# A change to a kernel

A Trainium2 kernel in Tile. Each change is traced through the code before it is run; then its result is given, and at the end why.

## The inputs

From the reference program:

~~~python
D_MODEL = 1024
BATCH = 1
SEQ = 1024
DEPTH = 1
GRID_W = 64
CTX_LEN = 256
D_SSM = D_MODEL // 2
SSM_GROUP_CH = 16
SSM_GROUPS = D_SSM // SSM_GROUP_CH
SSM_STATE = 64
D_POOL = D_MODEL // 2
POOL_WINDOWS = (2, 4, 8, 16)
POOL_GROUP_CH = D_POOL // len(POOL_WINDOWS)
FFN_HIDDEN = ((8 * D_MODEL // 3 + 255) // 256) * 256
RMS_EPS = 1e-6
DT_MIN = 1e-3
DT_MAX = 1e-1
kernel_name = "hybrid_s5_pool_prefix_dit_block"
_drawn_inputs = setup_inputs
def setup_inputs(seed: int = 0) -> dict:
    key = jax.random.key(seed)
    ks = jax.random.split(key, 28)
    f32 = jnp.float32
    def nrm(k, shape, scale):
        return jax.random.normal(k, shape, f32) * scale
    G, P, CH = SSM_GROUPS, SSM_STATE, SSM_GROUP_CH
    n_idx = jnp.arange(P, dtype=f32)
    return {
        "x": nrm(ks[0], (BATCH, SEQ, D_MODEL), 1.0),
        "c": nrm(ks[1], (BATCH, D_MODEL), 1.0),
        "ctx": nrm(ks[2], (BATCH, CTX_LEN, D_MODEL), 1.0),
        "c_ctx": nrm(ks[3], (D_MODEL,), 1.0),
        "w_mod": nrm(ks[4], (DEPTH, D_MODEL, 6 * D_MODEL), 0.5 * D_MODEL ** -0.5),
        "b_mod": nrm(ks[5], (DEPTH, 6 * D_MODEL), 0.01),
        "norm1_g": 1.0 + nrm(ks[6], (DEPTH, D_MODEL), 0.05),
        "norm2_g": 1.0 + nrm(ks[7], (DEPTH, D_MODEL), 0.05),
        "w_in": nrm(ks[8], (DEPTH, D_MODEL, D_SSM + D_POOL + 2 * D_MODEL), D_MODEL ** -0.5),
        "s5_a_re": -0.5 + nrm(ks[9], (DEPTH, 2, G, P), 0.01),
        "s5_a_im": math.pi * n_idx + nrm(ks[10], (DEPTH, 2, G, P), 0.01),
        "s5_log_dt": jax.random.uniform(ks[11], (DEPTH, 2, G), f32, math.log(DT_MIN), math.log(DT_MAX)),
        "s5_b_re": nrm(ks[12], (DEPTH, 2, G, P, CH), (2 * CH) ** -0.5),
        "s5_b_im": nrm(ks[13], (DEPTH, 2, G, P, CH), (2 * CH) ** -0.5),
        "s5_c_re": nrm(ks[14], (DEPTH, 2, G, CH, P), (2 * P) ** -0.5),
        "s5_c_im": nrm(ks[15], (DEPTH, 2, G, CH, P), (2 * P) ** -0.5),
        "s5_d": nrm(ks[16], (DEPTH, D_SSM), 0.5),
        "w_glu": nrm(ks[17], (DEPTH, D_SSM, D_SSM), D_SSM ** -0.5),
        "b_glu": nrm(ks[18], (DEPTH, D_SSM), 0.01),
        "pool_w": nrm(ks[19], (DEPTH, len(POOL_WINDOWS), POOL_GROUP_CH, POOL_GROUP_CH), POOL_GROUP_CH ** -0.5),
        "pool_scale": 1.0 + nrm(ks[20], (DEPTH, D_POOL), 0.1),
        "w_branch_a": nrm(ks[21], (DEPTH, D_SSM, D_MODEL), D_SSM ** -0.5),
        "w_branch_b": nrm(ks[22], (DEPTH, D_POOL, D_MODEL), D_POOL ** -0.5),
        "w_out": nrm(ks[23], (DEPTH, D_MODEL, D_MODEL), D_MODEL ** -0.5),
        "w_ffn_in": nrm(ks[24], (DEPTH, D_MODEL, 2 * FFN_HIDDEN), D_MODEL ** -0.5),
        "w_ffn_out": nrm(ks[25], (DEPTH, FFN_HIDDEN, D_MODEL), FFN_HIDDEN ** -0.5),
        "final_norm_g": 1.0 + nrm(ks[26], (D_MODEL,), 0.05),
    }
def setup_inputs(seed=0):
    import zlib
    import numpy as np
    out = dict(_drawn_inputs(seed))
    spreads = {}
    factors = {'ctx': 64.0,
     'c_ctx': 64.0,
     'b_mod': 5.765,
     'norm1_g': 6.41,
     'norm2_g': 3.575,
     's5_a_re': 64.0,
     's5_a_im': 64.0,
     's5_log_dt': 64.0,
     's5_b_re': 64.0,
     's5_b_im': 64.0,
     's5_c_re': 64.0,
     's5_c_im': 64.0,
     'w_glu': 8.0,
     'b_glu': 64.0,
     'pool_scale': 3.741}
    for name, (base, spread) in spreads.items():
        noise = np.random.default_rng([zlib.crc32(name.encode()), seed]).standard_normal(out[name].shape)
        drawn = base * np.exp(spread * noise) if base else spread * noise
        out[name] = __import__('jax').numpy.asarray(drawn.astype(out[name].dtype))
    for name, factor in factors.items():
        out[name] = (out[name] * factor).astype(out[name].dtype)
    return out
~~~

## The kernel

This version passes the check below. Parts that the changes do not touch are left out, as marked.

~~~python
import math
from collections import deque
from contextlib import ExitStack
import numpy as np
import concourse.bass as bass
import concourse.tile as tile
from concourse import mybir
from concourse.masks import make_identity
F32 = mybir.dt.float32
F32R = mybir.dt.float32r
I32 = mybir.dt.int32
AF = mybir.ActivationFunctionType
OP = mybir.AluOpType
D = 1024
FFN = 2816
NB = FFN // 256
# ... lines 17 to 19 left out
def half_pi_parts():
    parts, rest = [], math.pi / 2
    for _ in range(4):
# ... lines 23 to 33 left out
    def scalar_tensor_tensor(self, o, a, s, b, op0, op1):
        def emit(engine):
            if engine.engine == mybir.EngineType.Pool:
                engine.tensor_scalar(o, a, s, None, op0=op0)
                engine.tensor_tensor(o, o, b, op=op1)
            else:
                engine.scalar_tensor_tensor(o, a, s, b, op0=op0, op1=op1)
        self.queue.append(emit)
class Weights:
    def __init__(self, kernel):
        self.K = kernel
        self.jobs, self.units, self.raw, self.left = [], [], {}, {}
        self.loaded = self.done = 0
        self.ready, self.extra, self.quick = deque(), (), ()
# ... lines 48 to 50 left out
        self.left[j] = len(units)
        return [(j, s, c) for s, c in units]
    def load(self):
        if self.loaded == len(self.jobs):
            return
        parts, k, ncol = self.jobs[self.loaded]
        raw = self.K.raw()
        v = raw[:, :len(parts) * k * ncol].rearrange("p (s k m) -> p s k m", s=len(parts), k=k)
        for s, src in enumerate(parts):
            self.K.nc.sync.dma_start(v[:, s], src)
        self.raw[self.loaded] = v
        self.loaded += 1
    def prep(self):
        if self.done == len(self.units):
            return
        K, nc = self.K, self.K.nc
        j, s, c = self.units[self.done]
        self.done += 1
        k = self.jobs[j][1]
        src = self.raw[j][:, s, :, c:c + 128]
        if k == 8:
            t = [K.wt(self.done - 1 in self.extra) for _ in range(2)]
        else:
            w = K.wt()
            t = [w[:, 0:512], w[:, 512:1024]]
        hi, lo = (x.rearrange("p (k m) -> p k m", k=k) for x in t)
        nc.scalar.activation(hi, src, AF.Copy)
        (nc.vector if self.done - 1 in self.quick else nc.gpsimd).tensor_tensor(lo, src, hi.bitcast(F32), op=OP.subtract)
        self.ready.append((hi, lo))
        self.left[j] -= 1
        if not self.left[j]:
            self.load()
    def take(self, ahead=1):
        if not self.ready:
            self.prep()
        w = self.ready.popleft()
        for _ in range(ahead - len(self.ready)):
            self.prep()
        return w
class FfnWeights:
# ... lines 91 to 105 stand in the diff
                c = i * FFN + m * 128
                self.K.nc.sync.dma_start(r[:, i * 1024:i * 1024 + 1024].rearrange("p (k m) -> p k m", k=8),
                                         w[:, c:c + 128].rearrange("(k p) m -> p k m", p=128))
            self.m[m] = {f"A{i + 1}{k + 1}": r[:, i * 1024 + k * 512:i * 1024 + k * 512 + 512]
                         for i in range(2) for k in range(2)}
    def prep(self):
        if not self.todo:
            return
        m, name = self.todo.popleft()
        K, nc, b = self.K, self.K.nc, self.m[m]
        def put(name, a, c, op, o=None):
            b[name] = K.tmp() if o is None else o
            nc.vector.tensor_tensor(b[name], b[a], b[c], op=op)
        if name == "S1":
            put("S1", "A21", "A22", OP.add)
        elif name == "S3":
            put("S3", "A11", "A21", OP.subtract, b["A21"])
        elif name == "S2":
            put("S2", "S1", "A11", OP.subtract)
        elif name == "S4":
            put("S4", "A12", "S2", OP.subtract)
        n = self.count
        self.count += 1
        w = K.wt() if self.extra is None or n % 7 < 5 else self.extra.tile([128, 1024], F32R, name="wtx", bufs=2)
        src, hi, lo = b[name], w[:, 0:512], w[:, 512:1024]
        nc.scalar.activation(hi, src, AF.Copy)
        nc.gpsimd.tensor_tensor(lo, src, hi.bitcast(F32), op=OP.subtract)
# ... lines 133 to 139 stand in the diff
        return self.ready.popleft()
class Kernel:
    def __init__(self, tc, es, ins, out):
        self.tc, self.nc, self.es, self.out = tc, tc.nc, es, out
        self.__dict__.update(ins)
        self.W = {}
    def pool(self, name, side="left", bufs=1, space=None):
        kw = {"space": space} if space is not None else {"side": side, "reuse_waits": "tile"}
        return self.tc.tile_pool(name=name, bufs=bufs, **kw)
    def tmp(self):
        return self.const.tile([128, 512], F32, name="tmp", bufs=3)
    def raw(self):
        return self.wp.tile([128, 2048], F32, name="raw", bufs=2)
    def wt(self, extra=False):
        return (self.xp if extra else self.wp).tile([128, 1024], F32R, name="wt", bufs=2 if extra else 5)
    def psum(self):
        return self.ps.tile([128, 512], F32, name="ps")
    def mm3(self, outs, wh, wl, acts, first, last):
        nc = self.nc
        for o, (ah, al) in zip(outs, acts):
            nc.tensor.matmul(o, wh, ah, start=first, stop=False)
        for o, (ah, al) in zip(outs, acts):
            nc.tensor.matmul(o, wh, al, start=False, stop=False)
        for o, (ah, al) in zip(outs, acts):
            nc.tensor.matmul(o, wl, ah, start=False, stop=last)
# ... lines 165 to 167 left out
        for i, ss in enumerate(cols):
            nc.vector.tensor_scalar(v[i], ss, 1.0 / D, EPS, op0=OP.mult, op1=OP.add)
        for i, ss in enumerate(cols):
# ... lines 171 to 173 left out
        for _ in range(3):
# ... lines 175 to 179 left out
    def rstd(self, pool, ss, n, tag, bufs=1, V=None):
        V = V or self.nc.vector
# ... lines 182 to 187 left out
        for _ in range(3):
# ... lines 189 to 195 left out
    def drain(self, n=None, engine=None):
        while self.queue and (n is None or n > 0):
            self.queue.popleft()(engine or self.nc.vector)
            if n is not None:
                n -= 1
    def run(self):
        tc, nc, es = self.tc, self.nc, self.es
        self.const = es.enter_context(self.pool("const"))
        self.wp = es.enter_context(self.pool("weights"))
        self.ps = es.enter_context(self.pool("ps", bufs=8, space=bass.MemoryType.PSUM))
        self.dram = es.enter_context(self.pool("scratch", space=bass.MemoryType.DRAM))
        es.enter_context(tc.manual_schedule())
        dr = self.dram
        self.uT = [dr.tile([128, 8, 160], F32, name=f"uT{m}") for m in range(4)]
        self.ETd = [[dr.tile([128, 8, 128], F32, name=f"ETd{m}{d}") for d in range(2)] for m in range(4)]
        self.Fd = [dr.tile([128, 2, 8, 128], F32, name=f"Fd{m}") for m in range(4)]
        self.Md = [dr.tile([128, 8, 2, 128], F32, name=f"Md{m}") for m in range(4)]
        self.yT = [dr.tile([128, 8, 128], F32, name=f"yT{m}") for m in range(4)]
        self.dT = [dr.tile([128, 1024], F32, name=f"dT{j}") for j in range(4)]
# ... lines 215 to 221 stand in the diff
        hs, par, bpar = ExitStack(), ExitStack(), ExitStack()
        self.par = par.enter_context(self.pool("par", side="right"))
        self.bpar = bpar.enter_context(self.pool("bpar", side="right"))
        self.startup(hs)
        self.input_proj()
        bpar.close()
        vs = ExitStack()
        self.vp = vs.enter_context(self.pool("v"))
        self.sp = vs.enter_context(self.pool("span"))
        self.section = {}
        eps = ExitStack()
# ... lines 233 to 235 left out
        eps.close()
        with self.pool("extra", side="right") as self.xp:
            W = self.W8
            n = W.done - len(W.ready)
            W.extra = (n + 2,)
# ... lines 241 to 243 left out
        with self.pool("fpool", side="right") as fp:
# ... lines 245 to 248 left out
            next(halves)
            for _ in side:
                pass
            for m in range(4):
                self.f_phase(fp, m, loads)
                if m == 1:
                    next(halves)
        par.close()
        vs.close()
        self.ap1 = es.enter_context(self.pool("acts1", side="right"))
        self.bp = es.enter_context(self.pool("bpool", side="right"))
        self.late_gates()
        hs.close()
        self.ap2 = es.enter_context(self.pool("acts2"))
        rows = ExitStack()
# ... lines 264 to 271 stand in the diff
        cols = lambda w, c, n: w[:, c:c + n].rearrange("(k p) m -> p k m", p=128)
        two = [(0, 0), (0, 128)]
        w_in = self.w_in[0]
        W.units += W.job([cols(w_in, 896, 128)], 8, 128, [(0, 0)])
        for c in list(range(0, 512, 256)) + list(range(2048, 3072, 256)) + list(range(1024, 2048, 256)):
            W.units += W.job([cols(w_in, c, 256)], 8, 256, two)
            if c == 1280:
                W.units += W.job([self.pool_w[0].rearrange("j c m -> c j m")], 4, 128, [(0, 0)])
        W.units += W.job([cols(self.w_glu[0], 0, 512)], 4, 512, [(0, i * 128) for i in range(4)])
        for c in range(0, D, 256):
            W.units += W.job([cols(w[0], c, 256) for w in (self.w_branch_b, self.w_branch_a)], 4, 256,
                             [(s, i) for i in (0, 128) for s in (0, 1)])
    def load_small(self, sp, i):
# ... lines 285 to 288 left out
        self.rows[i] = sp.tile([sum(n for _, n in srcs), 128], F32, name=f"rows{i}")
        at = 0
        for src, n in srcs:
            nc.sync.dma_start(self.rows[i][at:at + n, :], src.rearrange("(k p) -> k p", p=128))
            at += n
# ... lines 294 to 318 left out
    def columns(self, i):
        nc, rows = self.nc, self.rows[i]
        n, at = rows.shape[0], (0, 16, 72)[i]
# ... lines 322 to 334 left out
    def window_sizes(self, sp):
# ... lines 336 to 340 left out
        lo = sp.tile([128, 64], F32, name="plo")
# ... lines 342 to 347 left out
    def modulate(self, p, w, m, z, dst, sub=None):
        nc = self.nc
        tmp = self.tmp()
# ... lines 351 to 356 left out
    def startup(self, hs):
# ... lines 358 to 379 left out
        def split_slab(k):
            t = self.wt()
            hi, lo = t[:, 0:384], t[:, 384:768]
# ... lines 383 to 385 left out
        ss = sp.tile([128, 8], F32, name="ss")
        def squares(t, engine=None):
            if engine is None:
                nc.scalar.activation(self.h[1][:, 7], x3[:, t], AF.Square, accum_out=ss[:, t:t + 1])
            else:
                engine.scalar_tensor_tensor(self.h[1][:, 6], x3[:, t], 1.0, x3[:, t], op0=OP.mult, op1=OP.mult,
                                            accum_out=ss[:, t:t + 1])
        rs = {}
        def rstds(*ts):
            rs.update(zip(ts, self.rstds(sp, [ss[:, t:t + 1] for t in ts], f"r{ts[0]}")))
        def scale(t, engine):
# ... lines 397 to 401 left out
        rows = {}
        def mod_rows(kp):
            rows[kp] = sp.tile([128, 512], F32, name="mrow")
# ... lines 405 to 432 left out
        def mm(kt, q, js=(0, 1, 2)):
            wh, wl = slabs[kt]
            ah, al = (x[:, kt, q * 512:q * 512 + 512] for x in self.h)
            for i, (w, a) in enumerate(((wh, ah), (wl, ah), (wh, al))):
                for j in js:
                    nc.tensor.matmul(self.ub[j][q], w[:, j * 128:j * 128 + 128], a, start=(kt == 0 and i == 0),
                                     stop=(kt == 7 and i == 2))
# ... lines 440 to 443 left out
        self.rows = {}
# ... lines 445 to 592 left out
    def square_ctx(self, t):
        if t == 0:
            self.css = self.bpar.tile([128, 2, 2], F32, name="css")
        for q in range(2):
            self.nc.scalar.activation(self.h[1][:, 7, 0:512], self.xc[:, t, q * 512:q * 512 + 512], AF.Square,
                                      accum_out=self.css[:, q, t:t + 1])
    def scale_ctx(self):
        V, ss = Later(self.queue), self.css
# ... lines 601 to 604 left out
    def input_proj(self):
# ... lines 606 to 655 left out
        for m in range(4):
            ps = self.proj(hc, side)
# ... lines 658 to 668 left out
    def proj(self, hc=None, side=None, ahead=1):
        wh, wl = self.W8.take(ahead)
        ps = [self.psum() for _ in range(3 if hc else 2)]
# ... lines 672 to 680 left out
    def pool_diff(self, ep, j):
        nc = self.nc
        G = nc.gpsimd
        w = WINDOWS[j]
        ps = yield
        up = ep.tile([128, 80, 16], F32, name="up", bufs=2)
# ... lines 687 to 692 left out
        cur, lo, hi, width = up, 0, 80, 2
        while True:
# ... lines 695 to 698 left out
            cur, lo, hi = s, lo + a, hi - b
# ... lines 700 to 728 left out
    def s5_load_b(self):
        nc = self.nc
        self.nats = {}
        raw = self.raw()
# ... lines 733 to 738 left out
        raw = self.raw()
# ... lines 740 to 757 left out
        V = Later(self.queue)
# ... lines 759 to 762 left out
        V.tensor_tensor(own, own, br, op=OP.mult)
        V.tensor_tensor(exc, exc, bi, op=OP.mult)
        V.tensor_tensor(own, own, exc, op=OP.add)
# ... lines 766 to 770 left out
        V = Later(self.queue)
        self.own_exc = {k: par.tile([128, 2, 64, 16], F32, name=k + "parts") for k in "bc"}
        tmp = self.own_exc["c"].rearrange("p a q c -> p (a q c)")
# ... lines 774 to 783 left out
        def ts(a, s1, op0, s2=None, op1=None, o=None):
# ... lines 785 to 814 left out
        are, aim, ldt = (self.aparam[:, i] for i in range(3))
# ... lines 816 to 889 left out
        V.tensor_tensor(big, re(a, k), br, op=OP.mult)
        V.tensor_tensor(big2, im(a, k), bi, op=OP.mult)
        V.tensor_tensor(re(d, k), big, big2, op=OP.subtract)
        V.tensor_tensor(big, re(a, k), bi, op=OP.mult)
        V.tensor_tensor(big2, im(a, k), br, op=OP.mult)
        V.tensor_tensor(im(d, k), big, big2, op=OP.add)
    def s5_powers(self):
        V, tmp, AR, AI = self.nc.vector, self.tmp(), self.AR, self.AI
# ... lines 898 to 906 left out
        before = None
# ... lines 908 to 933 left out
    def build_f(self, sp):
        nc = self.nc
        sh = [128, 4, 9, 16]
        before, ends = None, None
# ... lines 938 to 946 left out
        for i in range(18):
            u, d = i // 2, 1 - i % 2
            if i < 16:
# ... lines 950 to 955 left out
                F, t1 = (x.rearrange("p (g s c) -> p g s c", g=4, c=16) for x in self.ef_tiles(sp))
# ... lines 957 to 964 left out
            if before:
# ... lines 966 to 970 left out
                for g in range(4):
                    at = (bd * 32 + bu * 4 + g) * 16
# ... lines 973 to 984 left out
        self.V = V = [vp.tile([128, 9, 32, 20], F32, name=f"V{d}") for d in range(2)]
# ... lines 986 to 1018 left out
    def scan_steps(self):
        nc, sp, V = self.nc, self.sp, self.V
        C, P, A = nc.vector, nc.gpsimd, nc.scalar
# ... lines 1022 to 1048 left out
        X = work[:, 0:4].rearrange("p (z i) (s q) -> p z (i s) q", z=2, q=64)
        tot = [V[0][:, 8], V[1][:, 0]]
        for lo, first, n in ((16, 0, 4), (0, 4, 15)):
# ... lines 1052 to 1066 left out
        T = [V[0][:, 0, :, 0:16], V[1][:, 8, :, 0:16]]
# ... lines 1068 to 1077 left out
    def gate(self, name, m0, m1, side=None, ahead=1):
        for m in range(m0, m1):
            self.sigmoids(name, m, self.proj(None, side, ahead))
    def sigmoids(self, name, m, ps, qs=(0, 1)):
# ... lines 1082 to 1085 left out
    def half_gates(self, name, m, side=None):
        wh, wl = self.W8.take()
# ... lines 1088 to 1123 left out
    def at1(self, dt=F32R):
        return self.ap1.tile([128, 512], dt, name="a1", bufs=36)
    def at2(self, dt=F32R):
        return self.ap2.tile([128, 512], dt, name="a2", bufs=32)
    def ld(self, src=None):
        t = self.bp.tile([128, 512], F32, name="ld", bufs=7)
        if src is not None:
            self.nc.sync.dma_start(t, src)
        return t
    def split_a(self, src, new, eng=None, sub=None):
        hi, lo = new(), new()
        if eng:
            eng.tensor_copy(hi, src)
        else:
            self.nc.scalar.activation(hi, src, AF.Copy)
        (sub or self.nc.gpsimd).tensor_tensor(lo, src, hi.bitcast(F32), op=OP.subtract)
        return hi, lo
    def mod_sections(self, todo):
# ... lines 1142 to 1144 left out
        def load(i):
            if i < n:
                h, k = divmod(i, 8)
                c = todo[h // 2] * D + h % 2 * 512
                w[i] = self.ld()
                nc.sync.dma_start(w[i], self.w_mod[0, k * 128:k * 128 + 128, c:c + 512])
# ... lines 1151 to 1180 left out
        def steps():
# ... lines 1182 to 1197 left out
    def row(self, src, name):
        row = self.rp.tile([128, 1024], F32, name=name)
        self.nc.sync.dma_start(row, bass.AP(tensor=src.tensor, offset=src.offset, ap=[[0, 128], [1, D]]))
        return row
    def late_gates(self):
        nc = self.nc
        ys, ds, self.yb = {}, {}, []
        todo = [("d", 0), ("d", 1), ("d", 2), ("y", 0), ("d", 3), ("y", 1), ("y", 2), ("y", 3)]
        def tiles():
            srcs = []
            for kind, j in todo:
                for q in range(2):
                    srcs.append((kind, j, q, self.dT[j][:, q * 512:q * 512 + 512] if kind == "d" else
                                 self.yT[j][:, q * 4:q * 4 + 4].rearrange("p t n -> p (t n)")))
            got = [self.ld(srcs[i][3]) for i in range(3)]
            for i, (kind, j, q, _) in enumerate(srcs):
                if i + 3 < len(srcs):
                    got.append(self.ld(srcs[i + 3][3]))
                (ds if kind == "d" else ys).setdefault(j, []).append(
                    self.split_a(got[i], self.at1, nc.vector, nc.vector if i % 2 else None))
                yield
        def pool_mm(j):
            ps = [self.psum() for _ in range(2)]
            self.mm3(ps, ph[:, j], pl[:, j], ds.pop(j), True, True)
            row = []
# ... lines 1223 to 1227 left out
        tiles = tiles()
        sections = self.mod_sections((2, 3, 4))
# ... lines 1230 to 1242 left out
        self.sections = sections
        self.ys = [ys[m] for m in range(4)]
    def branch(self, acts, left, side=None):
        wh, wl = self.W8.take(min(2, left))
        ps = [self.psum() for _ in range(2)]
# ... lines 1248 to 1252 left out
    def branches(self):
        nc = self.nc
        ya = []
        for m in range(4):
            ps = self.branch(self.ys, 2, self.sections)
            ts = []
            for q in range(2):
                t, u = self.ld(), self.ld()
                nc.scalar.activation(t, ps[q], AF.Sigmoid, bias=self.cols[:, 84 + m:85 + m])
                hi, lo = self.ys[m][q]
# ... lines 1263 to 1296 left out
    def out_proj(self, merged, rows):
        nc, W = self.nc, self.W
        self.up = FfnWeights(self)
        self.up.load(0)
        self.up.load(1)
        def mm(p, k, t, q):
            s = slice((t % 4) * 128, (t % 4) * 128 + 128)
            mh, ml = (a[:, s] for a in merged[k][t // 4])
            wh, wl = W[k, q]
            nc.tensor.matmul(p, mh, wh, start=(k == 0), stop=False)
            nc.tensor.matmul(p, mh, wl, start=False, stop=False)
            nc.tensor.matmul(p, ml, wh, start=False, stop=(k == 7))
        x1 = [[None, None] for _ in range(8)]
# ... lines 1310 to 1317 left out
        ps = [self.psum() for _ in range(8)]
# ... lines 1319 to 1331 left out
        h2 = [[None, None] for _ in range(8)]
        sh2, sc2 = self.section[3], self.section[4]
        rs, xs = {}, {}
        def norm(t):
            rs[t] = self.row_rstd(x1[t], "n")
        def scale(t):
            xs[t] = [self.at1(F32) for _ in range(2)]
            for q in range(2):
                nc.vector.tensor_scalar(xs[t][q], x1[t][q], rs[t], None, op0=OP.mult)
        def transposed(hh, kt, tm, eng):
            p = self.psum()
# ... lines 1343 to 1345 left out
            if eng is nc.vector:
                eng.tensor_scalar(tm, p, sc2[:, kt:kt + 1], sh2[:, kt:kt + 1], op0=OP.mult, op1=OP.add)
            else:
                eng.activation(tm, p, AF.Identity, scale=sc2[:, kt:kt + 1], bias=sh2[:, kt:kt + 1])
        def trans0():
            for kt in range(8):
                tm = self.ld()
                transposed(0, kt, tm, nc.vector if kt % 2 else nc.scalar)
                nc.sync.dma_start(self.b0d[kt], tm)
                h2[kt][0] = self.split_a(tm, self.at2 if kt < 4 else self.at1, None, nc.vector if kt % 2 else None)
                yield
        def trans1():
            f = {}
            for i in range(4):
                for kt in (i, i + 4):
                    f[kt] = (self.at2 if kt < 4 else self.at1)(F32)
# ... lines 1362 to 1383 stand in the diff
            for k in range(8):
                mm(p, k, t, 1)
                if t == 6 and k in (0, 2, 4, 6, 7) or t == 5 and k in (3, 5, 7):
# ... lines 1387 to 1392 stand in the diff
            if t == 6:
                scale(4)
            if t == 7:
                scale(5)
            evac(p, t, 1)
            norm(t)
            if 2 <= t <= 3:
                scale(t - 2)
            for q in range(2):
                nc.sync.dma_start(self.x1d[t][q], x1[t][q])
# ... lines 1403 to 1410 stand in the diff
        ss = bp.tile([128, 2], F32, name=tag + "ss", bufs=2)
        for q in range(2):
            nc.scalar.activation(self.tmp(), xt[q], AF.Square, accum_out=ss[:, q:q + 1])
        s1 = bp.tile([128, 1], F32, name=tag + "s1", bufs=2)
        nc.vector.tensor_tensor(s1, ss[:, 0:1], ss[:, 1:2], op=OP.add)
        return self.rstd(bp, s1, 1, tag, 6)
    def ffn_in(self, h2, T, trans1):
        nc, up = self.nc, self.up
        B = {"B11": [h2[k][0] for k in range(4)], "B21": [h2[k][0] for k in range(4, 8)],
             "B12": [h2[k][1] for k in range(4)], "B22": [h2[k][1] for k in range(4, 8)], **T}
        V, A = nc.vector, nc.scalar
        def product(p, w, acts, first=True, last=True, side=None, on=False):
            for k in range(4):
                (wh, wl), (ah, al) = (x[:, k] for x in w), acts[k]
                nc.tensor.matmul(p, wh, ah, start=first and k == 0, stop=False, skip_group_check=on)
                nc.tensor.matmul(p, wh, al, start=False, stop=False, skip_group_check=on)
# ... lines 1427 to 1459 stand in the diff
            w = up.take()
            if name in ("M1", "M2", "M5", "M7"):
                p = st[name] = self.psum()
            else:
                p = st[{"M6": "M1", "M3": "M5", "M4": "M7"}[name]]
            product(p, w, B[{"M1": "B11", "M2": "B21", "M5": "T1", "M7": "T3", "M6": "T2", "M3": "B22", "M4": "T4"}[name]],
                    name in ("M1", "M2", "M5", "M7"), on=name in ("M6", "M3", "M4"))
            if name == "M1":
                st["m1"] = self.ld()
                A.activation(st["m1"], p, AF.Copy)
            elif name == "M2":
                g = st["g0"] = self.at1(F32)
                V.tensor_tensor(g, p, st.pop("m1"), op=OP.add)
                A.activation(g, g, AF.Silu)
            elif name == "M5":
                st["m5"] = self.ld()
                A.activation(st["m5"], p, AF.Copy)
            elif name == "M6":
                q5 = st["u1"] = self.at2(F32)
                V.tensor_tensor(q5, p, st.pop("m5"), op=OP.add)
                V.tensor_tensor(q5, st["M7"], q5, op=OP.add)
                st["q"] = self.ld()
                A.activation(st["q"], p, AF.Copy)
            elif name == "M3":
                g = self.at1(F32)
# ... lines 1485 to 1586 stand in the diff
_INS = ["x", "c", "ctx", "c_ctx", "w_mod", "b_mod", "norm1_g", "norm2_g", "w_in", "s5_a_re", "s5_a_im",
        "s5_log_dt", "s5_b_re", "s5_b_im", "s5_c_re", "s5_c_im", "s5_d", "w_glu", "b_glu", "pool_w",
        "pool_scale", "w_branch_a", "w_branch_b", "w_out", "w_ffn_in", "w_ffn_out", "final_norm_g"]
_OUTS = [((1, 1024, 1024), "float32")]
def kernel(**inputs):
    import numpy as _np
    import concourse.bacc as _bacc
    import concourse.tile as _tile
    from concourse import mybir as _mybir
# ... lines 1596 to 1604 left out
    with _tile.TileContext(nc, schedule_with_timeline_sim=True) as tc:
        with ExitStack() as es:
            Kernel(tc, es, args, out).run()
    r = _run(nc, [arrays], core_ids=[0])
    return r.results[0]["out_0_dram"]
~~~

## The check

Each version is built for the chip and then run in the instruction-level simulator with its race detector on. The run must end, and the outputs must be finite and agree with the reference within bounds. A version can fail by a data race, a semaphore race, a deadlock, NaN or inf, wrong values, a read of memory that it has not written, or a refusal by the build. The simulator fills memory that was never written with NaN and refuses most reads of bytes that still belong to an earlier tile. Tile gives a tile its slot at its first write; tiles of one tag take their slots in the order in which the code first writes them, while other ready work may be reordered; a deadlock over slots is found when the kernel is built.

## Change 1, to the kernel above

~~~diff
--- before.py
+++ after.py
@@ -91,15 +91,18 @@
     OPERAND = {"M1": "A11", "M2": "A12", "M5": "S1", "M7": "S3", "M6": "S2", "M3": "S4", "M4": "A22"}
     def __init__(self, kernel):
         self.K = kernel
-        n, self.m = 2 * NB, {}
+        self.m = {}
+        self.order = [m for i in range(NB) for m in (i, i + NB)]
         rest = ("M5", "M7", "M6", "M3", "M4")
-        self.products = [(m, x) for m in (1, 2) for x in ("M1", "M2")] + [(m, x) for m in (1, 2) for x in rest]
-        self.products += [(m, x) for m in range(3, n) for x in ("M1", "M2") + rest]
+        ms = self.order[1:3]
+        self.products = [(m, x) for m in ms for x in ("M1", "M2")] + [(m, x) for m in ms for x in rest]
+        self.products += [(m, x) for m in self.order[3:] for x in ("M1", "M2") + rest]
         self.todo = deque([(0, x) for x in ("A11", "A12", "A21", "A22")] +
                           [(m, self.OPERAND[x]) for m, x in self.products])
         self.ready, self.extra, self.count = deque(), None, 0
-    def load(self, m):
-        if m < 2 * NB:
+    def load(self, n):
+        if n < 2 * NB:
+            m = self.order[n]
             r = self.K.raw()
             w = self.K.w_ffn_in[0]
             for i in range(2):
@@ -133,7 +136,7 @@
         self.ready.append([x.rearrange("p (k m) -> p k m", k=4) for x in (hi, lo)])
         if name == "A22":
             del self.m[m]
-            self.load(m + 2)
+            self.load(self.order.index(m) + 2)
     def take(self):
         if not self.ready:
             self.prep()
@@ -215,7 +218,8 @@
         self.gd = dr.tile([2, 1024], F32, name="gd")
         self.x1d = [[dr.tile([128, 512], F32, name=f"x1d{t}{q}") for q in range(2)] for t in range(8)]
         self.b0d = [dr.tile([128, 512], F32, name=f"b0d{k}") for k in range(8)]
-        self.hidd = [[dr.tile([128, 512], F32, name=f"hidd{m}{q}") for q in range(2)] for m in range(2 * NB)]
+        self.opd = {(x, i): dr.tile([128, 512], F32, name=f"{x}d{i}") for i in range(NB)
+                    for x in ("A11", "A12", "A22", "S1", "S2", "S3", "S4", "T1", "T2", "T3", "T4")}
         self.sigd = {c: [dr.tile([128, 1024], F32, name=f"sig{c}{m}") for m in range(8)] for c in "ab"}
         self.queue = deque()
         self.weight_order()
@@ -264,8 +268,6 @@
         self.rp = rows.enter_context(self.pool("rowsp"))
         merged = self.branches()
         self.ffn_in(*self.out_proj(merged, rows))
-        self.wx.close()
-        self.rp = es.enter_context(self.pool("rowsp2"))
         self.ffn_out()
     def weight_order(self):
         W = self.W8 = Weights(self)
@@ -1362,22 +1364,30 @@
                     transposed(1, kt, f[kt], nc.vector if kt < 4 else nc.scalar)
                     h2[kt][1] = self.split_a(f[kt], self.at2 if kt < 4 else self.at1, None, nc.vector if kt < 4 else None)
                 yield
-            V = nc.vector
+            V, b = nc.vector, {}
+            def put(name, t, lo=None):
+                T[name].append(self.split_a(t, self.at2 if name == "T4" or len(T[name]) % 2 else self.at1, None, lo))
             for i in range(4):
-                b12, b22 = f[i], f[i + 4]
-                b11, b21 = self.ld(self.b0d[i]), self.ld(self.b0d[i + 4])
-                V.tensor_tensor(b11, b12, b11, op=OP.subtract)
-                V.tensor_tensor(b12, b22, b12, op=OP.subtract)
-                V.tensor_tensor(b22, b22, b11, op=OP.subtract)
-                V.tensor_tensor(b21, b21, b22, op=OP.subtract)
-                for j, (name, t) in enumerate((("T1", b11), ("T3", b12), ("T2", b22), ("T4", b21))):
-                    T[name].append(self.split_a(t, self.at2 if j % 2 else self.at1, None, V if j == 0 else None))
+                b[i] = self.ld(self.b0d[i])
+                V.tensor_tensor(b[i], f[i], b[i], op=OP.subtract)
+                put("T1", b[i], V if i % 2 else None)
+                yield
+            for i in range(4):
+                V.tensor_tensor(f[i], f[i + 4], f[i], op=OP.subtract)
+                put("T3", f[i], V if i % 2 else None)
+                yield
+            for i in range(4):
+                V.tensor_tensor(f[i + 4], f[i + 4], b[i], op=OP.subtract)
+                b[i] = self.ld(self.b0d[i + 4])
+                put("T2", f[i + 4], V if i % 2 else None)
+                yield
+            for i in range(4):
+                V.tensor_tensor(b[i], b[i], f[i + 4], op=OP.subtract)
+                put("T4", b[i], V if i % 2 else None)
                 yield
         T = {n: [] for n in ("T1", "T2", "T3", "T4")}
         load_x(0, 1)
         load_x(1, 1)
-        self.up.prep()
-        self.up.prep()
         steps = trans0()
         for t in range(8):
             p = self.psum()
@@ -1387,6 +1397,8 @@
                     next(steps)
             if t + 2 < 8:
                 load_x(t + 2, 1)
+            if t < 4:
+                self.up.prep()
             if t == 4:
                 scale(2)
                 scale(3)
@@ -1403,8 +1415,7 @@
         for t in range(6, 8):
             scale(t)
         rows.close()
-        self.wx = ExitStack()
-        self.up.extra = self.wx.enter_context(self.pool("wextra"))
+        self.up.extra = self.es.enter_context(self.pool("wextra"))
         return h2, T, trans1()
     def row_rstd(self, xt, tag):
         nc, bp = self.nc, self.bp
@@ -1427,33 +1438,63 @@
                 nc.tensor.matmul(p, wl, ah, start=False, stop=last and k == 3, skip_group_check=on)
                 if side:
                     next(side, None)
-        def store(m, q, t):
-            nc.sync.dma_start(self.hidd[m][q], t)
+        hid, later = {}, deque()
+        def store(x, i, t):
+            nc.sync.dma_start(self.opd[x, i], t)
+        def finished(m, q, t):
+            i, x = m % NB, f"A{q + 1}{m // NB + 1}"
+            hid[i, x] = t
+            if x != "A21":
+                store(x, i, t)
+            if not all((i, y) in hid for y in ("A11", "A21", "A12", "A22")):
+                return
+            a11, a21, a12, a22 = (hid.pop((i, y)) for y in ("A11", "A21", "A12", "A22"))
+            def sums():
+                s3 = self.at2(F32)
+                V.tensor_tensor(s3, a11, a21, op=OP.subtract)
+                store("S3", i, s3)
+                V.tensor_tensor(a21, a21, a22, op=OP.add)
+                store("S1", i, a21)
+                yield
+                V.tensor_tensor(a11, a21, a11, op=OP.subtract)
+                store("S2", i, a11)
+                V.tensor_tensor(a12, a12, a11, op=OP.subtract)
+                store("S4", i, a12)
+                yield
+            later.append(sums())
+        def out_sums():
+            for i in range(NB):
+                w = {}
+                for x in ("B12", "B11"):
+                    w[x] = self.ld(self.out_block(x, i))
+                yield
+                V.tensor_tensor(w["B11"], w["B12"], w["B11"], op=OP.subtract)
+                store("T1", i, w["B11"])
+                w["B22"] = self.ld(self.out_block("B22", i))
+                yield
+                V.tensor_tensor(w["B12"], w["B22"], w["B12"], op=OP.subtract)
+                store("T3", i, w["B12"])
+                V.tensor_tensor(w["B22"], w["B22"], w["B11"], op=OP.subtract)
+                store("T2", i, w["B22"])
+                w["B21"] = self.ld(self.out_block("B21", i))
+                yield
+                V.tensor_tensor(w["B21"], w["B21"], w["B22"], op=OP.subtract)
+                store("T4", i, w["B21"])
+                yield
         w = [up.take() for _ in range(4)]
         for _ in range(3):
             up.prep()
-        for q in range(2):
-            pg, pu = self.psum(), self.psum()
-            b1, b2 = (B["B11"], B["B21"]) if q == 0 else (None, None)
-            if q == 0:
-                product(pg, w[0], b1, True, False)
-                product(pg, w[1], b2, False, True)
-                product(pu, w[2], b1, True, False, trans1)
-                product(pu, w[3], b2, False, True, trans1)
-                for x, lo in (("B12", 0), ("B22", 4)):
-                    B[x] = [h2[k][1] for k in range(lo, lo + 4)]
-            else:
-                for p, (i, j) in ((pg, (0, 1)), (pu, (2, 3))):
-                    for k in range(4):
-                        for z, x in ((i, "B12"), (j, "B22")):
-                            (wh, wl), (ah, al) = (y[:, k] for y in w[z]), B[x][k]
-                            nc.tensor.matmul(p, wh, ah, start=k == 0 and z == i, stop=False)
-                            nc.tensor.matmul(p, wh, al, start=False, stop=False)
-                            nc.tensor.matmul(p, wl, ah, start=False, stop=k == 3 and z == j)
-            t = self.tmp()
+        b1, b2 = B["B11"], B["B21"]
+        pg, pu = self.psum(), self.psum()
+        product(pg, w[0], b1, True, False)
+        product(pg, w[1], b2, False, True)
+        product(pu, w[2], b1, True, False)
+        product(pu, w[3], b2, False, True, trans1)
+        def first(q, pg, pu):
+            t = (self.at1, self.at2)[q](F32)
             A.activation(t, pg, AF.Silu)
             V.tensor_tensor(t, t, pu, op=OP.mult)
-            store(0, q, t)
+            finished(0, q, t)
         state = {}
         def step(m, name):
             st = state.setdefault(m, {})
@@ -1485,102 +1526,189 @@
                 V.tensor_tensor(g, p, st["q"], op=OP.add)
                 A.activation(g, g, AF.Silu)
                 V.tensor_tensor(g, g, st.pop("u1"), op=OP.mult)
-                store(m, 1, g)
+                finished(m, 1, g)
             elif name == "M4":
                 u = st.pop("q")
                 V.tensor_tensor(u, p, u, op=OP.add)
                 g = st.pop("g0")
                 V.tensor_tensor(g, g, u, op=OP.mult)
-                store(m, 0, g)
-        sections = self.mod_sections((5,))
-        for n, (m, name) in enumerate(up.products):
+                finished(m, 0, g)
+        first(0, pg, pu)
+        step(*up.products[0])
+        step(*up.products[1])
+        B["B12"], B["B22"] = ([h2[k][1] for k in range(lo, lo + 4)] for lo in (0, 4))
+        pg, pu = self.psum(), self.psum()
+        for p, (i, j) in ((pg, (0, 1)), (pu, (2, 3))):
+            for k in range(4):
+                for z, x in ((i, "B12"), (j, "B22")):
+                    (wh, wl), (ah, al) = (y[:, k] for y in w[z]), B[x][k]
+                    nc.tensor.matmul(p, wh, ah, start=k == 0 and z == i, stop=False)
+                    nc.tensor.matmul(p, wh, al, start=False, stop=False)
+                    nc.tensor.matmul(p, wl, ah, start=False, stop=k == 3 and z == j)
+                next(trans1, None)
+        first(1, pg, pu)
+        for _ in range(4):
+            next(trans1, None)
+        for n in (2, 3):
+            up.prep()
+            up.prep()
+            step(*up.products[n])
+            for _ in range(2):
+                next(trans1, None)
+        sections, sums = self.mod_sections((5,)), out_sums()
+        order = up.order
+        for n, (m, name) in enumerate(up.products[4:]):
             step(m, name)
             up.prep()
-            if 3 <= m <= 6:
+            if later and next(later[0], 0) == 0:
+                later.popleft()
+            at = order.index(m)
+            if 3 <= at <= 6:
                 next(sections, None)
-            if (m, name) == (7, "M1"):
+            if (at, name) == (7, "M1"):
                 for _ in sections:
                     pass
-            if (m, name) == (8, "M1"):
+            if (at, name) == (8, "M1"):
                 self.gather_sections()
-            if (m, name) == (9, "M1"):
+            if (at, name) == (9, "M1"):
                 self.finish_sections()
+            if at >= 8 and name in ("M2", "M7", "M3", "M4"):
+                next(sums, None)
+            if at == 2 * NB - 1 and name == "M7":
+                self.down = self.down_products()
+        for x in (*later, sums):
+            for _ in x:
+                pass
+    def out_block(self, x, i):
+        r, c = ((i + (int(x[1]) - 1) * NB) * 128, (int(x[2]) - 1) * 512)
+        return self.w_ffn_out[0][r:r + 128, c:c + 512]
+    def down_products(self):
+        V = self.nc.vector
+        todo = [(x, a, b, i) for x, a, b in (("M1", "A11", "B11"), ("M2", "A12", "B21"), ("M6", "S2", "T2"),
+                                              ("M5", "S1", "T1"), ("M7", "S3", "T3"), ("M3", "S4", "B22"),
+                                              ("M4", "A22", "T4")) for i in range(NB)]
+        raw, ready = deque(), deque()
+        todo, left = deque(todo), len(todo)
+        def load():
+            if todo:
+                x, a, b, i = todo.popleft()
+                s, t = self.at1(F32), self.at2(F32)
+                self.nc.sync.dma_start(s, self.opd[a, i])
+                self.nc.sync.dma_start(t, self.out_block(b, i) if b[0] == "B" else self.opd[b, i])
+                raw.append((s, t))
+        def split():
+            if raw:
+                s, t = raw.popleft()
+                ready.append((self.split_a(s, self.at1), self.split_a(t, self.at2, None, V)))
+        for _ in range(3):
+            load()
+        split()
+        while left:
+            left -= 1
+            load()
+            split()
+            yield ready.popleft()
     def ffn_out(self):
         nc = self.nc
-        V, A = nc.vector, nc.scalar
-        n = 2 * NB
-        w_out = self.w_ffn_out[0]
-        g2row, self.fin = self.row(self.gd[1], "g2row"), self.row(self.final_norm_g, "finrow")
-        fin = [self.fin[:, q * 512:q * 512 + 512] for q in range(2)]
-        steps = [(q, m) for q in range(2) for m in range(n)]
-        raw, ops = {}, {}
-        def load(i):
-            if i < len(steps):
-                q, m = steps[i]
-                raw[i] = ([self.ld(self.hidd[m][j]) for j in range(2)],
-                          self.ld(w_out[m * 128:m * 128 + 128, q * 512:q * 512 + 512]))
-        def split(i):
-            if i < len(steps):
-                q, m = steps[i]
-                h, w = raw.pop(i)
-                V.tensor_tensor(w, w, g2row[:, q * 512:q * 512 + 512], op=OP.mult)
-                ops[i] = [self.split_a(h[0], self.at2), self.split_a(h[1], self.at2, None, V)], self.split_a(w, self.at1)
-        def mm(p, i, t, first, last):
-            h, (wh, wl) = ops[i]
-            ah, al = (a[:, (t % 4) * 128:(t % 4) * 128 + 128] for a in h[t // 4])
-            nc.tensor.matmul(p, ah, wh, start=first, stop=False)
-            nc.tensor.matmul(p, ah, wl, start=False, stop=False)
-            nc.tensor.matmul(p, al, wh, start=False, stop=last)
-        x1 = [[None, None] for _ in range(8)]
+        V, A, G = nc.vector, nc.scalar, nc.gpsimd
+        rows = self.raw()
+        for i, v in enumerate((self.gd[1], self.final_norm_g)):
+            nc.sync.dma_start(rows[:, i * D:i * D + D], bass.AP(tensor=v.tensor, offset=v.offset, ap=[[0, 128], [1, D]]))
+        g2, fin = ([rows[:, i * D + q * 512:i * D + q * 512 + 512] for q in range(2)] for i in range(2))
+        ops = self.down
+        R = range(4)
+        def tiles(p, w, i, a, first, on):
+            (ah, al), (wh, wl) = w
+            s = slice(a * 128, a * 128 + 128)
+            nc.tensor.matmul(p, ah[:, s], wh, start=first and i == 0, stop=False, skip_group_check=on)
+            nc.tensor.matmul(p, ah[:, s], wl, start=False, stop=False, skip_group_check=on)
+            nc.tensor.matmul(p, al[:, s], wh, start=False, stop=i == NB - 1, skip_group_check=on)
+        def product(ps, first=True, late=0, done=None):
+            for i in range(NB - late):
+                w = next(ops)
+                for a in R:
+                    tiles(ps[a], w, i, a, first, not first)
+            ws = [next(ops) for _ in range(late)]
+            for a in R if late else ():
+                for j, w in enumerate(ws):
+                    tiles(ps[a], w, NB - late + j, a, first, not first)
+                done(a)
+        banks = lambda: [self.psum() for _ in R]
         ss = [self.bp.tile([128, 2], F32, name=f"fss{t}") for t in range(8)]
-        def load_x1(t, q):
-            x1[t][q] = self.at1(F32)
-            nc.sync.dma_start(x1[t][q], self.x1d[t][q])
-        def sums(t, q, p):
-            x = x1[t][q]
-            V.tensor_tensor(x, x, p, op=OP.add)
-            A.activation(self.tmp(), x, AF.Square, accum_out=ss[t][:, q:q + 1])
-        late = 4
-        load(0)
-        load(1)
-        split(0)
-        ps = [self.psum() for _ in range(8)]
-        for i, (q, m) in enumerate(steps[:-late]):
-            load(i + 2)
-            split(i + 1)
-            if q == 0 and m == n - 4:
-                for t in range(8):
-                    load_x1(t, 0)
-            for t in range(8):
-                mm(ps[t], i, t, m == 0, m == n - 1)
-                if m == n - 1:
-                    sums(t, 0, ps[t])
-                    ps[t] = self.psum()
-            ops.pop(i)
-            if q == 1 and m in range(1, 9):
-                t = m - 1
-                nc.gpsimd.tensor_tensor(x1[t][0], x1[t][0], fin[0], op=OP.mult)
-            if q == 1 and m in range(9, 17):
-                load_x1(m - 9, 1)
-        for i in range(len(steps) - late, len(steps)):
-            load(i + 2)
-            split(i + 1)
-        rs = {}
-        def norm(t):
+        x1 = {}
+        def load_x1(h, q):
+            for a in R:
+                t = x1[h * 4 + a, q] = self.at1(F32)
+                nc.sync.dma_start(t, self.x1d[h * 4 + a][q])
+        def add_to(p, c, q, t, old):
+            if c is not None:
+                V.tensor_tensor(c, p, c, op=OP.add)
+                p = c
+            else:
+                c = self.tmp()
+            V.tensor_tensor(c, p, g2[q], op=OP.mult)
+            V.tensor_tensor(old, c, old, op=OP.add)
+            A.activation(self.tmp(), old, AF.Square, accum_out=ss[t][:, q:q + 1])
+        def norm(t, early):
             s1 = self.bp.tile([128, 1], F32, name="fs1", bufs=2)
             V.tensor_tensor(s1, ss[t][:, 0:1], ss[t][:, 1:2], op=OP.add)
             r = self.rstd(self.bp, s1, 1, "f", 6)
-            V.scalar_tensor_tensor(x1[t][1], x1[t][1], r, fin[1], op0=OP.mult, op1=OP.mult)
-            nc.sync.dma_start(self.out_rows(t, 1), x1[t][1])
-            A.activation(x1[t][0], x1[t][0], AF.Copy, scale=r)
-            nc.scalar.dma_start(self.out_rows(t, 0), x1[t][0])
-        for t in range(8):
-            for i in range(len(steps) - late, len(steps)):
-                mm(ps[t], i, t, False, i == len(steps) - 1)
-            sums(t, 1, ps[t])
-            if t > 0:
-                norm(t - 1)
-        norm(7)
+            for q in (1 - early, early):
+                x = x1[t, q]
+                if q == early:
+                    A.activation(x, x, AF.Copy, scale=r)
+                else:
+                    V.scalar_tensor_tensor(x, x, r, fin[q], op0=OP.mult, op1=OP.mult)
+                (nc.scalar if q == early else nc.sync).dma_start(self.out_rows(t, q), x)
+        def copies(ps):
+            ts = [self.at2(F32) for _ in R]
+            for t, p in zip(ts, ps):
+                A.activation(t, p, AF.Copy)
+            return ts
+        Y = banks()
+        product(Y)
+        m1 = copies(Y)
+        load_x1(0, 0)
+        X = banks()
+        product(X)
+        for a in R:
+            add_to(X[a], m1[a], 0, a, x1[a, 0])
+        for a in R:
+            G.tensor_tensor(x1[a, 0], x1[a, 0], fin[0], op=OP.mult)
+        product(Y, False)
+        q = copies(Y)
+        F = banks()
+        product(F)
+        q5 = []
+        load_x1(1, 1)
+        for a in R:
+            q5.append(self.at2(F32))
+            V.tensor_tensor(q5[a], F[a], q[a], op=OP.add)
+        Z = banks()
+        product(Z)
+        load_x1(1, 0)
+        for a in R:
+            add_to(Z[a], q5[a], 1, 4 + a, x1[4 + a, 1])
+        for a in R:
+            G.tensor_tensor(x1[4 + a, 1], x1[4 + a, 1], fin[1], op=OP.mult)
+        load_x1(0, 1)
+        product(F, False)
+        for a in R:
+            c = self.tmp()
+            V.tensor_tensor(c, F[a], q[a], op=OP.add)
+            V.tensor_tensor(c, c, g2[1], op=OP.mult)
+            V.tensor_tensor(x1[a, 1], c, x1[a, 1], op=OP.add)
+            A.activation(self.tmp(), x1[a, 1], AF.Square, accum_out=ss[a][:, 1:2])
+            norm(a, 0)
+        for a in R:
+            V.tensor_tensor(q[a], q[a], g2[0], op=OP.mult)
+            V.tensor_tensor(x1[4 + a, 0], x1[4 + a, 0], q[a], op=OP.add)
+        def done(a):
+            add_to(Z[a], None, 0, 4 + a, x1[4 + a, 0])
+            if a:
+                norm(4 + a - 1, 1)
+        product(Z, False, 4, done)
+        norm(7, 1)
     def out_rows(self, t, q):
         return bass.AP(tensor=self.out.tensor, offset=self.out.offset + t * D + q * 512,
                        ap=[[8 * D, 8], [64 * D, 16], [1, 512]])
~~~

### Trace

1. Hunks in order.
- `FfnWeights.__init__`/`load`: the block order becomes 0, 11, 1, 12, ..., 10, 21; tags `raw`, `wt`.
- `prep`: the next load is found through `order.index(m) + 2`.
- `run`: DRAM tiles `hidd` become `opd`, 11 names x 11 blocks; `wx.close()` and `rowsp2` go.
- `trans1`: four loops build T1, T3, T2, T4 with a new at1/at2 split; four preps move into `t < 4`.
- `wextra` stays open on `es`.
- `ffn_in`: `finished`, `sums`, `out_sums`, `first`, a new order of nexts on `trans1`, and `self.down`.
- `out_block`, `down_products` and `ffn_out`: the down projection becomes seven products over four-bank groups.

2. Weight order. Is every block loaded before it is split? `load(0)` fetches 0 and `load(1)` fetches 11. The fourth prep is (0, A22), which calls `load(2)`, fetching block 1. The todo entries are 0-3 for block 0; 4, 5 for block 11 (A11, A12); 6, 7 for block 1; then 8 is (11, S1). Two raw slots hold 11 and 1; block 12 is loaded at (11, A22), after that raw's last split. Each load precedes its users.

3. `wt` slots. Counts 0-3 take four of five `wt` slots in out_proj while `extra` is None. `w = [up.take() for _ in range(4)]` takes these, then three preps use count 4 (`wt`) and 5, 6 (`wtx`, two slots): seven of seven live. `products[0]` and `products[1]` take counts 4 and 5 without a new prep. Counts 7 and 8 come at n = 2, after the second-half matmuls that last read `w[0..3]`. The ready list is then 6, 7, 8; n = 2 takes 6, n = 3 adds 9 and 10 and takes 7, leaving three, and the loop keeps step and prep equal. No prep needs a slot freed only by later code.

4. `trans1` has 4 + 4x4 = 20 yields. `product(pu, w[3], b2, False, True, trans1)` makes four nexts, completing `h2[k][1]` before B12/B22 are assigned. The second half makes 2x4 = 8 (T1, T3), then four (T2), then 2x2 (T4): 20. M5 first runs in `products[4]`, after all of them. Values: T1 = B12-B11, T3 = B22-B12 in `f[i]`, T2 = B22-T1 in `f[i+4]`, T4 = B21-T2 in the reloaded `b[i]`. Each in-place result overwrites a value not needed again: `f[i]` after T1 and T3, `b[i]` after T2.

5. at2 has 32 slots; does the new T split overflow? B11 8, B12 8, T1/T3/T2 4 each, T4 8 total 36. B12 is read last in the second-half block of matmuls, before any T4 write, so T4 finds 8 + 12 + 1 (the tile of `first(1)`) = 21 and ends at 29. Afterwards `u1` adds one and `s3` one: 31. Before T4, the peak with `f[0..3]` is 8 + 8 + 4 + 4 and T3's growth, at most 28. Release must follow last access, not the Python reference in `B`: the earlier version held B11, B12, T3, T4 = 32 in at2 plus `u1`, which could not have fitted otherwise. Closed by that count.

6. at1 has 36. Before T4: B21 8, `f[4..7]` 4, B22 8, T1/T3/T2 12 = 32, plus A11 of block 0 and `g0` of block 11 = 34; `g0` of block 1 comes after two `f` tiles are used up. Afterwards 28 are steady, plus A11, A22, A12 and the other `g0`: 32. A steady block pair holds four hidden tiles, plus one new `g0` while `sums` finishes: about 33. Each fits.

7. `ld` has seven: four `b` tiles plus a replacement or `m1` make five. Later `out_sums` holds at most four beside one of m1/m5/q (M6 pops m5 before q is made). Sections end at position 7 and `out_sums` starts at 8. `mod_sections` is partly left out, but it no longer meets the `b` tiles.

8. Hidden blocks. Could `sums` overwrite an operand before it is stored? `finished` issues the stores of A11, A12, A22 before appending `sums`; the in-place writes then are dependencies on tracked tiles. A21 is not stored and no product reads it. For i = 0: S3 = A11-A21, S1 = A21+A22, S2 = S1-A11, S4 = A12-S2. The generator yields None, so `next(later[0], 0) == 0` only holds when exhausted. The last pair is appended at (21, M4) and drained by `for x in (*later, sums)`.

9. `out_sums` needs 44 yields; positions 8 to 21 with four names give 56 nexts, and the drain covers any rest. Thus each `opd` tile is written before `ffn_out`. `self.down` is only a generator object; its first load occurs at the first `next(ops)`.

10. `down_products`: 7x11 = 77 entries. Three loads and one split precede iteration one, so the splits done at iteration k are min(77, k+1), and `ready` is never empty. Consumers take 11 per product: 77. Product order is M1, M2, M6, M5, M7, M3, M4, matching Y, X, Y, F, Z, F, Z.

11. PSUM. Y and X fill eight banks. M6 adds into Y with `start=False`; does that add rather than overwrite? The Trainium skill's PSUM page says a matmul without the first flag adds where the bit is set, and ScalarE copies do not change bits. M1 set all of Y's columns and no other group writes those banks meanwhile. F needs four banks: X's readers finished in `add_to`, Y's in the second `copies`. Z takes the other four. F and Z are then live together, exactly eight.

12. Algebra: C11 = M1+M2; q = M1+M6; C22 = M7+M5+q; C12 = M5+M3+q; C21 = M7+M4+q, where T4 = B21-T2 carries the sign. Rows A are token halves and columns hidden halves; `x1` targets are (a,0), (4+a,1), (a,1), (4+a,0), consistent. `g2` now multiplies the result instead of the weight, including `q[a]` separately for C21.

13. Tail with `late=4`: i runs 0..6, then 7..10 per bank with stop at 10, and `done(a)` follows. Each `ss` column is written before its `norm`; the GpSimd multiplication by `fin` follows the Square that reads the same tile. `early` selects the pre-multiplied half for the Copy. GpSimd touches SBUF only, and each VectorE operation takes at most one PSUM input.

14. `rows = self.raw()` takes a raw slot whose FFN use is over; `gd` was written at position 9. at2 in `ffn_out` holds m1, then q and q5 (up to 8), raw loads and at most five pairs; at1 holds up to 16 `x1`, about four loads and ten split tiles. Neither reaches its limit. `wextra` remaining open replaces `rowsp2`; no new large tag appears.

15. Forecast: no step finds a fault. The riskiest access is T4's third pair in at2, which needs B12's slots; the second-half matmuls standing before `for n in (2, 3)` close it. Remaining doubt lies in left-out lines and rounding of a second seven-product scheme. The version is expected to pass.

Verdict before the run: it passes the check (chance of passing: 82 in 100).

### Result

The version passed the check.

## Why change 1 passed

A near version deadlocked:

~~~text
DeadlockException: Deadlock detected!
Tile a1_6536 (needed by I-6537, InstTensorTensor from kernel.py::1526) is waiting for a slot of tag 'a1' (without tag= or offset=, a tile's tag is its name) of pool 'acts1' (bufs=36); all of that tag's slots are held by a1_5667, a1_5668, a1_5685, a1_5686, a1_5703, a1_5704, a1_5718, a1_5719, a1_5883, a1_5884, a1_5908, a1_5909, a1_5933, a1_5934, a1_5958, a1_5959, a1_6008, a1_6009, a1_6034, a1_6035, a1_6058, a1_6059, a1_6080, a1_6081, a1_6101, a1_6102, a1_6115, a1_6116, a1_6150, a1_6151, a1_6181, a1_6185, a1_6186, a1_6376, a1_6428, a1_6445.
[cut]
~~~

From that version to this one:

~~~diff
--- before.py
+++ after.py
@@ -1367,5 +1367,5 @@
             V, b = nc.vector, {}
             def put(name, t, lo=None):
-                T[name].append(self.split_a(t, self.at2 if len(T[name]) % 2 else self.at1, None, lo))
+                T[name].append(self.split_a(t, self.at2 if name == "T4" or len(T[name]) % 2 else self.at1, None, lo))
             for i in range(4):
                 b[i] = self.ld(self.b0d[i])
~~~

The tag that ran out in the near version is `a1`, 36 slots. In the near version B21 and B22 hold 8 each and two pairs of each of T1, T3, T2, T4 hold 16: 32 tiles that stay for the whole block loop. The message's holder list matches: sixteen pairs, then the singles a1_6181, a1_6376, a1_6428 and a1_6445. The waiting instruction is M3's `V.tensor_tensor(g, p, st["q"], op=OP.add)`.

By id order, a1_6181 is likely block 1's `g0`, later its A11; a1_6376 its A21; a1_6445 block 12's `g0`. a1_6428 likely comes from `mod_sections`, whose steps are left out. M3's `g` is then tile 37. A11 and A21 are read again in `sums`, which needs all four quarters, and one of the missing ones, A22, is that `g`; under `manual_schedule` everything written behind it on VectorE waits too, so no slot can free.

`self.at2 if name == "T4" or len(T[name]) % 2 else self.at1` moves T4's two `a1` pairs away: 28 stay and the same moment needs 33. `a2` can take them because B12 is last read in the matmuls before `for n in (2, 3)`: afterwards B11 8, T1/T3/T2 12 and T4 8 make 28 of 32, with room for `u1` and `s3`. The rule, that a tile waits while all slots of its tag are held, comes from the message.

On a chip. No chip run of this version is shown, and a pass in the simulator leaves that open.

The trace in hindsight. The forecast was right. Step 6 decided it: 28 lasting `a1` tiles, and 33 at the moment where the near version stuck. Its fifth tile is likely misnamed: "plus one new `g0` while `sums` finishes". Both parts of `sums` are issued by the end of the next block's M1 iteration, before M2 makes that `g0`; the message instead shows a1_6428, likely from `mod_sections`. Step 15 is false in "T4's third pair in at2, which needs B12's slots": with B12 counted there are 8 + 8 + 12 + 1 = 29, so the first pair gives 31 and the second already needs them. Step 5's 31 overcounts: `u1` is popped at M3 before `s3` is made, so 28 + 2 = 30. Step 14's `gd` at position 9 rested on left-out lines. The pass settles the doubts about slots and rounding.

To carry over. When a change keeps result tiles alive until a later block completes a set, add the lasting tiles of that tag to all results and all other tiles of the tag held at the worst product, and check whether the next result still has a slot, since it may be what frees the others.
